# A change to a kernel

A Trainium2 kernel in Tile for eight cores. Each change is traced through the code before it is run; then its result is given, and at the end why.

## The inputs

From the reference program:

~~~python
D_MODEL = 1024
BATCH = 1
SEQ = 256
DEPTH = 2
CHUNK = 64
Q_BLOCK = 128
SPARSE_Q_BLOCK = 64
TOKEN_BLOCK = 128
D_MIX = D_MODEL
DIFF_WIDTH = D_MIX // 2
DSA_WIDTH = D_MIX - DIFF_WIDTH
DIFF_HEAD_DIM = 64
DIFF_V_DIM = 2 * DIFF_HEAD_DIM
DIFF_HEADS = DIFF_WIDTH // DIFF_V_DIM
DSA_HEAD_DIM = 64
DSA_HEADS = DSA_WIDTH // DSA_HEAD_DIM
IDX_HEADS = 4
IDX_DIM = 64
IDX_TOPK_MAX = 256
DIFF_QK_COLS = DIFF_HEADS * 2 * DIFF_HEAD_DIM
DIFF_V_COLS = DIFF_HEADS * DIFF_V_DIM
DSA_COLS = DSA_HEADS * DSA_HEAD_DIM
IDX_Q_COLS = IDX_HEADS * IDX_DIM
IN_WIDTHS = (DIFF_QK_COLS, DIFF_QK_COLS, DIFF_V_COLS, DSA_COLS, DSA_COLS, DSA_COLS, IDX_Q_COLS, IDX_DIM, IDX_HEADS)
V_SEGMENTS = (2, 5)
IN_COLS = sum(IN_WIDTHS)
PEER_HEADS = 8
PEER_N_KEYS = 128
PEER_N_EXPERTS = PEER_N_KEYS * PEER_N_KEYS
PEER_QUERY_DIM = 256
PEER_HALF_DIM = PEER_QUERY_DIM // 2
PEER_TOPK = 16
PLE_DIM = 256
LN_EPS = 1e-5
DEEPNORM_ALPHA = (2 * DEPTH) ** 0.25
DEEPNORM_BETA = (8 * DEPTH) ** -0.25
~~~

The reference program's inputs, by name, type and shape, before any split over the cores:

~~~text
x: bfloat16 [1, 256, 1024]
p: bfloat16 [2, 1, 256, 256]
ln_in_g: bfloat16 [1024]
ln_in_b: bfloat16 [1024]
w_in: bfloat16 [2, 1024, 3396]
w_out: bfloat16 [2, 1024, 1024]
diff_lambda: bfloat16 [2, 4, 64]
diff_subln_g: bfloat16 [2, 128]
ln1_g: bfloat16 [2, 1024]
ln1_b: bfloat16 [2, 1024]
peer_wq: bfloat16 [2, 1024, 2048]
peer_subkeys: bfloat16 [2, 8, 2, 128, 128]
peer_u: bfloat16 [2, 16384, 1024]
peer_v: bfloat16 [2, 16384, 1024]
ple_wg: bfloat16 [2, 1024, 1024]
ple_bg: bfloat16 [2, 1024]
ple_wp: bfloat16 [2, 256, 1024]
ln2_g: bfloat16 [2, 1024]
ln2_b: bfloat16 [2, 1024]
~~~

## The kernel

This version passes the check below. Parts that the changes do not touch are left out, as marked.

~~~python
import math
from concourse import mybir
import concourse.bass as bass
from concourse.masks import make_identity
BF = mybir.dt.bfloat16
F32 = mybir.dt.float32
U32 = mybir.dt.uint32
ALU = mybir.AluOpType
ACT = mybir.ActivationFunctionType
AX = mybir.AxisListType
RG = [list(range(8))]
ALL8 = ("core_a", "core_b", "hbm")
ALPHA = 4.0 ** 0.25
EPS = 1e-5
NEG = -1e30
SENT = -3e38
I32 = mybir.dt.int32
BLOCKS = ((0, 2, 16), (2, 3, 5), (5, 11, 2))
NC_ = 69
FBASE = 130000.0
FRES = 2048.0
FMIN = -31.7
def input_shard_spec():
    return {
        "x": (None, ALL8, None),
        "p": (None, None, ALL8, None),
        "peer_wq": (None, None, ALL8),
        "peer_subkeys": (None, ALL8, None, None, None),
        "peer_u": (None, ALL8, None),
        "peer_v": (None, ALL8, None),
    }
def kernel(tc, ins, outs):
    nc = tc.nc
    E = mybir.EngineType
    with tc.sbuf_pool(name="const", bufs=1) as cp, tc.sbuf_pool(name="wts", bufs=1) as wp, \
            tc.sbuf_pool(name="stage", bufs=7) as sp, tc.sbuf_pool(name="act", bufs=1) as ap, \
            tc.psum_pool(name="psA", bufs=4) as psA, tc.psum_pool(name="psT", bufs=2) as psT, \
            tc.psum_pool(name="psB", bufs=2) as psB:
        pid = nc.partition_id()
        with tc.manual_schedule(engines={E.PE, E.DVE, E.Activation, E.SP, E.Pool}):
            _body(tc, nc, ins, outs[0], pid, cp, wp, sp, ap, psA, psT, psB)
def _body(tc, nc, ins, out, pid, cp, wp, sp, ap, psA, psT, psB):
    grp = pid // 2
    half = pid % 2
    V, S, P, T = nc.vector, nc.scalar, nc.gpsimd, nc.tensor
    SYNC = mybir.DependencyInfo(mybir.DependencyClass.Sync, mybir.DependencyReason.DATA)
    def after(load, inst):
        tc.add_manual_dep(load.ins, inst.ins.name, SYNC, reason="paced load")
    xs = ap.tile([32, 1024], BF, name="xs", tag="ln_st")
# ... lines 50 to 54 left out
    W = {}
    def bulk(tile, dst, src, paced):
        d = nc.sync.dma_start(out=dst, in_=src)
        if paced is not None:
            after(d, paced)
    def feed(n, paced=None):
        for _ in range(n):
            if queue:
                queue.pop(0)(paced)
    def lazy(key, mk):
        if key not in W:
            W[key] = mk()
        return W[key]
    def q_w(l):
        src = ins["w_in"][l]
        def mk():
            return wp.tile([128, 8, 1092], BF, name="w_in_sb", tag="w")
        def idx(paced):
            t = lazy(("w", l), mk)
            bulk(t, t[:, :, 768:1092], src[:, 3072:3396].rearrange("(k p) c -> p k c", p=128), paced)
        queue.append(idx)
        for s in (0, 1, 3, 4, 2, 5):
            def seg(paced, s=s):
                t = lazy(("w", l), mk)
                bulk(t, t[:, :, s * 128:(s + 1) * 128],
                     src[:, bass.ds(grp * 128 + s * 512, 128)].rearrange("(k p) c -> p k c", p=128), paced)
            queue.append(seg)
    def q_mat(key, name, l, tag):
        src = ins[name][l].rearrange("(k p) c -> p k c", p=128)
        for k in range(8):
            def one(paced, k=k):
                t = lazy((key, l), lambda: wp.tile([128, 8, 1024], BF, name=key + "_sb", tag=tag))
                bulk(t, t[:, k, :], src[:, k, :], paced)
            queue.append(one)
    def q_wq(l):
        src = ins["peer_wq"][l].rearrange("(k p) c -> p k c", p=128)
        for k in range(2):
            def one(paced, k=k):
                t = lazy(("wq", l), lambda: wp.tile([128, 8, 256], BF, name="wq_sb"))
                bulk(t, t[:, k * 4:k * 4 + 4, :], src[:, k * 4:k * 4 + 4, :], paced)
            queue.append(one)
    def q_wp(l):
        src = ins["ple_wp"][l].rearrange("(k p) c -> p k c", p=128)
        def one(paced):
            t = lazy(("wp", l), lambda: wp.tile([128, 2, 1024], BF, name="wp_sb"))
            bulk(t, t[:], src, paced)
        queue.append(one)
    def q_v(l):
        src = ins["peer_v"][l].rearrange("(i j) d -> j i d", j=128)
        for i in range(16):
            def one(paced, i=i):
                t = lazy(("v", l), lambda: wp.tile([128, 16, 1024], BF, name="v_sb", tag="v"))
                bulk(t, t[:, i, :], src[:, i, :], paced)
            queue.append(one)
    uraw = {0: [], 1: []}
    def q_u(l, i0, i1):
        src = ins["peer_u"][l].rearrange("(i j) d -> j i d", j=128)
        for i in range(i0, i1):
            def one(paced, i=i):
                t = sp.tile([128, 1024], BF, name="u_raw")
                uraw[l].append(t)
                bulk(t, t[:], src[:, i, :], paced)
            queue.append(one)
    q_w(0)
    q_u(0, 0, 1)
    queue.insert(2, queue.pop())
    feed(1)
    vrow0 = cp.tile([16, 128], BF, name="vrow0")
    for i, nm in enumerate(("ln_in_g", "ln_in_b")):
        nc.sync.dma_start(out=vrow0[i * 8:i * 8 + 8, :], in_=ins[nm].rearrange("(k p) -> k p", p=128))
    feed(2)
    ident = cp.tile([128, 128], BF, name="ident")
    make_identity(nc, ident[:])
    id1k = cp.tile([128, 128], BF, name="id1k")
    onesb = cp.tile([128, 128], BF, name="onesb")
    P.memset(onesb[:], 1.0 / 1024.0)
    epst = cp.tile([128, 1], F32, name="epst")
    P.memset(epst[:], EPS)
    tbias = cp.tile([128, 1], F32, name="tbias")
    P.memset(tbias[:], -0.5 * FBASE / FRES)
    tab = cp.tile([128, 8, 4], F32, name="tab")
# ... lines 136 to 140 left out
    core = cp.tile([128, 1, 4], F32, name="core")
    ios = ap.tile([128, 256], F32, name="ios", tag="iacc")
    P.iota(ios[:], pattern=[[1, 256]], base=0, channel_multiplier=0, allow_small_or_imprecise_dtypes=True)
    iop = ap.tile([128, 256], F32, name="iop", tag="grv0")
    P.iota(iop[:], pattern=[[1, 256]], base=0, channel_multiplier=-1, allow_small_or_imprecise_dtypes=True)
    qz = cp.tile([128, 8, 128], BF, name="qz")
    P.memset(qz[:], 0.0)
    mx = [cp.tile([128, 8, 32], BF, name=f"mx{a}") for a in range(2)]
    for a in range(2):
        P.memset(mx[a][:], 0.0)
    zer = cp.tile([128, 128], BF, name="zer")
    P.memset(zer[:], 0.0)
    self_f = cp.tile([128, 2, 32], F32, name="self_f")
    P.iota(self_f[:], pattern=[[128, 2], [-1, 32]], base=0, channel_multiplier=1, allow_small_or_imprecise_dtypes=True)
    iotar = cp.tile([128, 128, 8], BF, name="iotar")
    P.iota(iotar[:], pattern=[[-1, 128], [0, 8]], base=127, channel_multiplier=0, allow_small_or_imprecise_dtypes=True)
    ioki = cp.tile([128, 128], I32, name="ioki")
    P.iota(ioki[:], pattern=[[-1, 128]], base=127, channel_multiplier=0)
    vec = cp.tile([128, 66], F32, name="vec")
    vec0 = cp.tile([128, 16], F32, name="vec0")
    def ln_T(xb, sq, x32, gcol, bcol, last=False, vec=None, mid=None):
        ps = psA.tile([128, 2, 32], F32, name="mm")
# ... lines 163 to 165 left out
        mean = ap.tile([128, 32], F32, name="ln_mean")
        V.tensor_copy(mean[:], ps[:, 0, :])
        m2 = ap.tile([128, 32], F32, name="ln_nm2")
        S.activation(m2[:], ps[:, 0, :], ACT.Square)
        var = ap.tile([128, 32], F32, name="ln_var")
        rstd = ap.tile([128, 32], F32, name="ln_rstd")
        xc = ap.tile([128, 8, 32], F32, name="ln_xc", tag="ln_xc")
        xg = ap.tile([128, 8, 32], F32, name="ln_xg", tag="ln_xg")
        xn = ap.tile([128, 8, 32], F32, name="ln_xn", tag="ln_xn")
        hb = ap.tile([128, 8, 32], BF, name="ln_hb")
        hv = (slice(0, 4), slice(4, 8))
        def bt(t):
            return t[:].unsqueeze(1).to_broadcast([128, 4, 32])
        def bk(c, h):
            return vec[:, c + h * 4:c + h * 4 + 4].unsqueeze(2).to_broadcast([128, 4, 32])
        V.tensor_sub(xc[:, hv[0]], x32[:, hv[0]], bt(mean))
        V.scalar_tensor_tensor(var[:], ps[:, 1, :], EPS, m2[:], op0=ALU.add, op1=ALU.subtract)
        lg = ap.tile([128, 32], F32, name="ln_lg")
        S.activation(lg[:], var[:], ACT.Ln)
        S.activation(rstd[:], lg[:], ACT.Exp, scale=-0.5)
        V.tensor_sub(xc[:, hv[1]], x32[:, hv[1]], bt(mean))
        if mid is not None:
            mid()
        for h in range(2):
# ... lines 190 to 194 left out
        h32 = ap.tile([128, 8, 32], F32, name="ln_h32")
        if not last:
            V.tensor_add(h32[:], xn[:], vec[:, bcol:bcol + 8].unsqueeze(2).to_broadcast([128, 8, 32]))
        return hb, h32, hb_i
    xtp = psT.tile([128, 8, 32], BF, name="tp")
    for k in range(8):
        T.transpose(xtp[:, k, :], xs[:, k * 128:(k + 1) * 128], ident[0:32, 0:32])
    xb0 = ap.tile([128, 8, 32], BF, name="ln_xb")
    sq0 = ap.tile([128, 8, 32], BF, name="ln_sq")
    V.tensor_copy(xb0[:], xtp[:])
    S.activation(sq0[:], xb0[:], ACT.Square)
    def warm0(n):
        ps = psA.tile([128, 512], F32, name="mm")
        for _ in range(n):
            T.matmul(ps[:], lhsT=ident[:], rhs=onesb[:].unsqueeze(1).to_broadcast([128, 4, 128]), start=True, stop=True)
    def mid0():
        warm0(1)
        vps = psT.tile([128, 16], BF, name="tp")
        T.transpose(vps[:], vrow0[:], ident[0:16, 0:16])
        V.tensor_copy(vec0[:], vps[:])
    hb, h32, hb_i = ln_T(xb0, sq0, xb0, 0, 8, vec=vec0, mid=mid0)
    vrow = cp.tile([66, 128], BF, name="vrow")
    for nm in ("ln1_g", "ln1_b", "ln2_g", "ln2_b"):
        S.dma_start(out=vrow[voff[nm]:voff[nm] + 16, :], in_=ins[nm].rearrange("l (k p) -> (l k) p", p=128))
    S.dma_start(out=vrow[64:66, :], in_=ins["diff_subln_g"][:, :])
    lamv = ap.tile([128, 512], BF, name="lamv", tag="gsd1")
    S.dma_start(out=lamv[:], in_=ins["diff_lambda"].rearrange("l a d -> (l a d)").unsqueeze(0).to_broadcast([128, 512]))
    skr = cp.tile([128, 4, 128], BF, name="skr")
    prow = cp.tile([32, 2, 256], BF, name="prow")
    bgr = cp.tile([8, 2, 128], BF, name="bgr")
    def q_small(paced):
        bulk(skr, skr[:], ins["peer_subkeys"].rearrange("l h c k d -> k (l h c) d"), paced)
        bulk(prow, prow[:], ins["p"].rearrange("l b t d -> t (l b) d"), paced)
        bulk(bgr, bgr[:], ins["ple_bg"].rearrange("l (k p) -> k l p", p=128), paced)
    def allgather(dst, src, pat):
        with tc.collective(replica_groups=RG, shared_outs=[dst], sems=1) as cc:
            (recv,) = cc.sems
            n = cc.remote_dma_broadcast_einops(dst, src, remote_sem=recv, repeat=pat)
            cc.wait_inc(recv, n, acquire=[dst])
    def alltoall(dst, src, pat):
        with tc.collective(replica_groups=RG, shared_outs=[dst], sems=1) as cc:
            (recv,) = cc.sems
            n = cc.remote_dma_broadcast_einops(dst, src, remote_sem=recv, rearrange=pat)
            cc.wait_inc(recv, n, acquire=[dst])
    def send(cc, i, dst, src, buf):
        n = cc.remote_dma_broadcast_einops(dst, src, remote_sem=cc.sems[i], rearrange="R p S f -> S p R f")
        cc.wait_inc(cc.sems[i], n, acquire=[buf])
    def gather_h(hb, nm, tag):
        t = ap.tile([128, 2, 8, 4, 32], BF, name=nm, tag=tag)
        with tc.collective(replica_groups=RG, shared_outs=[t[:, 0], t[:, 1]], sems=2) as cc:
            for h in range(2):
                n = cc.remote_dma_broadcast_einops(t[:, h].rearrange("p r k t -> p r (k t)"),
                                                   hb[:, h * 4:h * 4 + 4].rearrange("p k t -> p (k t)"),
                                                   remote_sem=cc.sems[h], repeat="R p f -> S p R f")
                cc.wait_inc(cc.sems[h], n, acquire=[t[:, h]])
        return t
    def hk(t, k):
        return t[:, k // 4, :, k % 4, :]
    hT = gather_h(hb, "hT", "R1")
    q_u(0, 1, 5)
    q_mat("wo", "w_out", 0, "wo")
    queue.append(q_small)
    q_u(0, 5, 9)
    q_wq(0)
    q_u(0, 9, 16)
    queue.insert(2, queue.pop(5))
    feed(9, hb_i)
    V.tensor_copy(core[:], tab[:, bass.ds(pid, 1), :])
    c128h, cslope, ct0, chalf = (core[:, 0, i:i + 1] for i in range(4))
    def mk_wik(l):
        w = W[("w", l)]
        wik = ap.tile([128, 8, 128], BF, name="wik")
        W[("wik", l)] = wik
        V.tensor_copy(wik[:, :, 0:64], w[:, :, 1024:1088])
        V.tensor_copy(wik[:, :, 64:128], w[:, :, 1024:1088])
    mk_wik(0)
    ce = cp.tile([128, 1], F32, name="ce")
# ... lines 272 to 274 left out
    vmask = cp.tile([128, 256], F32, name="vmask")
    dist = ap.tile([128, 256], F32, name="dist", tag="grv1")
    dist2 = ap.tile([128, 256], F32, name="dist2", tag="iacc")
    biasd = cp.tile([128, 256], BF, name="biasd")
    biass = cp.tile([128, 256], BF, name="biass")
    cslope2 = cp.tile([128, 1], F32, name="cslope2")
    dlt = cp.tile([8, 8, 32], BF, name="dlt")
    P.tensor_scalar(id1k[:], ident[:], 1024.0, None, op0=ALU.mult)
    P.tensor_copy(dlt[:], ident[0:8, 0:8].unsqueeze(2).to_broadcast([8, 8, 32]))
    lam_init = [0.8 - 0.6 * math.exp(-0.3 * i) for i in range(2)]
    sel = cp.tile([128, 2, 32], BF, name="sel")
    nlam = cp.tile([128, 2], F32, name="nlam")
    gsub = cp.tile([128, 2], F32, name="gsub")
    skT = cp.tile([128, 4, 128], BF, name="skT")
    pT = cp.tile([128, 4, 32], BF, name="pT")
    lsum = cp.tile([128, 2, 2], F32, name="lsum")
    lexp = cp.tile([128, 2, 2], F32, name="lexp")
    lpr = ap.tile([128, 2, 2, 64], F32, name="lpr", tag="gsd0")
    def late_pool():
        P.tensor_scalar(cslope2[:], cslope, 2.0, None, op0=ALU.mult)
        P.tensor_scalar(dist2[:], dist[:], cslope2[:, 0:1], None, op0=ALU.mult)
        P.tensor_add(biass[:], dist2[:], vmask[:])
        lv = lamv[:].rearrange("p (l a b d) -> p l a b d", l=2, a=2, b=2)
        for l in range(2):
            P.tensor_mul(lpr[:, l], lv[:, l, :, 0, :], lv[:, l, :, 1, :])
        P.tensor_scalar(sel[:], self_f[:], ct0, None, op0=ALU.is_equal)
    def late_v():
        V.tensor_scalar(vmask[:], ios[:], ce[:, 0:1], NEG, op0=ALU.is_ge, op1=ALU.mult)
        V.tensor_scalar(dist[:], iop[:], c128h, None, op0=ALU.subtract)
        V.scalar_tensor_tensor(dist[:], dist[:], -1.0, dist[:], op0=ALU.mult, op1=ALU.max)
        V.scalar_tensor_tensor(biasd[:], dist[:], cslope, vmask[:], op0=ALU.mult, op1=ALU.add)
        late_pool()
    lscr = ap.tile([128, 64], F32, name="lscr", tag="osq")
    small = []
    def late_b():
        for l in range(2):
            for a in range(2):
                S.activation(lscr[:], lpr[:, l, a, :], ACT.Identity, accum_out=lsum[:, l, a:a + 1])
        S.activation(lexp[:], lsum[:], ACT.Exp)
        vps = psT.tile([128, 66], BF, name="tp")
        T.transpose(vps[:], vrow[:], ident[0:66, 0:66])
        small.append(lambda: V.tensor_copy(vec[:], vps[:]))
        for l in range(2):
            small.append(lambda l=l: V.tensor_sub(nlam[:, l:l + 1], lexp[:, l, 1:2], lexp[:, l, 0:1]))
            gs = vec[:, voff["sub"] + l:voff["sub"] + l + 1]
            small.append(lambda l=l, gs=gs: V.tensor_scalar(gsub[:, l:l + 1], gs, 1.0 - lam_init[l], None, op0=ALU.mult))
            small.append(lambda l=l: V.tensor_scalar_add(nlam[:, l:l + 1], nlam[:, l:l + 1], -lam_init[l]))
    def late_c():
        skp = psA.tile([128, 4, 128], BF, name="mm")
        for i in range(4):
            T.transpose(skp[:, i, :], skr[:, i, :], ident[:])
        S.copy(skT[:], skp[:])
        ptp = psA.tile([128, 4, 32], BF, name="mm")
        for l in range(2):
            for k in range(2):
                T.transpose(ptp[:, l * 2 + k, :], prow[:, l, k * 128:(k + 1) * 128], ident[0:32, 0:32])
        S.copy(pT[:], ptp[:])
    def gap():
        if small:
            small.pop(0)()
    def warm(n):
        if n:
            ps = psA.tile([128, 512], F32, name="mm")
            for _ in range(n):
                T.matmul(ps[:], lhsT=ident[:], rhs=iotar[:, 0:64, :].rearrange("p a b -> p (a b)"), start=True, stop=True)
    UT = {}
    ucount = {0: 0, 1: 0}
    def units(l, n, eng, wide=False):
        for _ in range(n):
            i = ucount[l]
            if i >= 16:
                return
            if l not in UT:
                UT[l] = wp.tile([128, 16, 8, 128], BF, name="UT", tag="UT")
            while not uraw[l]:
                feed(1)
            ucount[l] += 1
            u = uraw[l].pop(0)
            tp = psB.tile([128, 8, 128], BF, name="pb") if wide else psT.tile([128, 8, 128], BF, name="tp")
            for k in range(8):
                T.transpose(tp[:, k, :], u[:, k * 128:(k + 1) * 128], ident[:])
            if eng == "S":
                S.copy(UT[l][:, i], tp[:])
            else:
                V.tensor_copy(UT[l][:, i], tp[:])
    warm0(7)
    for l in range(2):
        w = W[("w", l)]
        wik = W[("wik", l)]
        hq = ap.tile([128, 8, 128], BF, name="hq")
        hN = ap.tile([128, 8, 256], BF, name="hN", tag="R2")
        for h in range(2):
            V.tensor_copy(hq[:, h * 4:h * 4 + 4].rearrange("p k (r t) -> p r k t", r=4), hT[:, h, bass.ds(half * 4, 4)])
        if l == 0:
            late_v()
        def projP(ps, c0, q, ks, wt=None):
            for k in ks:
                lw = w[:, k, c0:c0 + 128] if wt is None else wt[:, k, :]
                T.matmul(ps[:], lhsT=lw, rhs=hq[:, k, :] if q else hk(hT, k), start=(k == 0), stop=(k == 7))
        def projT(c0, n, q, wt=None):
            ps = psA.tile([128, n], F32, name="mm")
            projP(ps, c0, q, range(8), wt)
            return ps
        ikp = psA.tile([128, 256], F32, name="mm")
        qps = [psA.tile([128, 128], F32, name="mm") for _ in range(2)]
        for ks in (range(4), range(4, 8)):
            projP(ikp, 0, False, ks, wik)
            if ks[0] == 4:
                ikT = ap.tile([128, 256], BF, name="ikT")
                S.copy(ikT[:], ikp[:])
            for a in range(2):
                projP(qps[a], 768 + a * 128, True, ks)
        for a in range(2):
            ps = qps[a]
            V.tensor_copy(qz[0:64, a * 2, :], ps[0:64, :])
            if a == 0:
                S.copy(qz[64:128, a * 2 + 1, :], ps[64:128, :])
            else:
                V.tensor_copy(qz[64:128, a * 2 + 1, :], ps[64:128, :])
        iwp = psA.tile([128, 4], F32, name="mm")
        for k in range(8):
            T.matmul(iwp[:], lhsT=hq[:, k, :], rhs=w[:, k, 1088:1092], start=(k == 0), stop=(k == 7))
        iw = ap.tile([128, 4], F32, name="iw")
        iw_i = V.tensor_copy(iw[:], iwp[:])
        for h in range(2):
            V.tensor_copy(hN[:, h * 4:h * 4 + 4].rearrange("p k (r t) -> p r k t", r=8), hT[:, h])
        feed(4, iw_i)
        acc = ap.tile([128, 256], F32, name="iacc", tag="iacc")
        rls = []
        for a in range(2):
            dp = psB.tile([128, 2, 256], F32, name="pb")
            for b in range(2):
                T.matmul(dp[:, b, :], lhsT=qz[:, a * 2 + b, :], rhs=ikT[:], start=True, stop=True)
            rl = ap.tile([128, 2, 256], F32, name=f"irelu{a}", tag=("psw", "psw2")[a])
            for b in range(2):
                S.activation(rl[:, b, :], dp[:, b, :], ACT.Relu)
            rls.append(rl)
        prev = vmask
        for a in range(2):
            for b in range(2):
                for c in range(2):
                    cs = slice(c * 128, c * 128 + 128)
                    V.scalar_tensor_tensor(acc[:, cs], rls[a][:, b, cs], iw[:, a * 2 + b:a * 2 + b + 1], prev[:, cs], op0=ALU.mult, op1=ALU.add)
                prev = acc
        m8 = ap.tile([128, 8, 8], F32, name="im8")
        def topk_max(r):
            r_ = V.max(m8[:, r, :], acc[:])
            gap()
            return r_
        def topk_rep(r):
            r_ = V.match_replace(acc[:], m8[:, r, :], acc[:], SENT)
            gap()
            return r_
        ps = projT(0, 128, True)
        S.mul(qz[0:64, 4, :], ps[0:64, :], 0.125)
        S.mul(qz[64:128, 5, :], ps[64:128, :], 0.125)
        ps = projT(128, 256, False)
        dkT = ap.tile([128, 256], BF, name="dkT")
        S.copy(dkT[:], ps[:])
        if l == 0:
            late_b()
        units(l, 1, "S")
        dsp = psB.tile([128, 2, 256], F32, name="pb")
        for m in range(2):
            T.matmul(dsp[:, m, :], lhsT=qz[:, 4 + m, :], rhs=dkT[:], start=True, stop=False)
            T.matmul(dsp[:, m, :], lhsT=ident[:], rhs=biasd[:], start=False, stop=True)
        topk_max(0)
        topk_rep(0)
        feed(4, topk_max(1))
        dmx = ap.tile([128, 2], F32, name="dmx")
        V.tensor_reduce(dmx[:, 0:1], dsp[:, 0, :], axis=AX.X, op=ALU.max, negate=True)
        topk_rep(1)
        V.tensor_reduce(dmx[:, 1:2], dsp[:, 1, :], axis=AX.X, op=ALU.max, negate=True)
        topk_max(2)
        units(l, 1, "S")
        units(l, l, "S")
        ps = projT(384, 128, True)
        S.mul(qz[0:64, 6, :], ps[0:64, :], 0.125)
        S.mul(qz[64:128, 7, :], ps[64:128, :], 0.125)
        ps = projT(512, 256, False)
        skTt = ap.tile([128, 256], BF, name="skTt")
        S.copy(skTt[:], ps[:])
        dpe = ap.tile([128, 2, 256], BF, name="dpe")
        dsm = ap.tile([128, 2], F32, name="dsm")
        for m in range(2):
            S.activation(dpe[:, m, :], dsp[:, m, :], ACT.Exp, bias=dmx[:, m:m + 1], accum_out=dsm[:, m:m + 1])
        units(l, l, "S")
        vv = ap.tile([128, 2, 256], BF, name="vv")
        for tk in range(2):
            ps = psA.tile([128, 2, 128], F32, name="mm")
            for c, c0 in ((0, 256), (1, 640)):
                for k in range(8):
                    T.matmul(ps[:, c, :], lhsT=hN[:, k, tk * 128:(tk + 1) * 128], rhs=w[:, k, c0:c0 + 128], start=(k == 0), stop=(k == 7))
            S.copy(vv[:, tk, :], ps[:].rearrange("p a b -> p (a b)"))
        topk_rep(2)
        topk_max(3)
        drc = ap.tile([128, 2], F32, name="drc")
        V.reciprocal(drc[:], dsm[:])
        topk_rep(3)
        dc1 = ap.tile([128, 1], F32, name="dc1")
        V.tensor_mul(dc1[:], drc[:, 1:2], nlam[:, l:l + 1])
        dp0 = ap.tile([128, 256], BF, name="dp0")
        S.mul(dp0[:], dpe[:, 0, :], drc[:, 0:1])
        feed(3 * l, topk_max(4))
        topk_rep(4)
        dp1 = ap.tile([128, 256], BF, name="dp1")
        S.mul(dp1[:], dpe[:, 1, :], dc1[:, 0:1])
        topk_max(5)
        topk_rep(5)
        feed(2 - l, topk_max(6))
        topk_rep(6)
        topk_max(7)
        topk_rep(7)
        ssps = []
        for m in range(2):
            ssp = psB.tile([128, 256], F32, name="pb")
            T.matmul(ssp[:], lhsT=qz[:, 6 + m, :], rhs=skTt[:], start=True, stop=False)
            T.matmul(ssp[:], lhsT=ident[:], rhs=(biass if m == 0 else biasd)[:], start=False, stop=False)
            ssps.append(ssp)
        warm(3 * l)
        tp = psA.tile([128, 2, 128], F32, name="mm")
        for k in range(2):
            for j, dpx in enumerate((dp0, dp1)):
                T.matmul(tp[:, k, :], lhsT=dpx[:, k * 128:(k + 1) * 128], rhs=ident[:], start=(j == 0), stop=(j == 1))
        warm(2 * l)
        wdT = ap.tile([128, 2, 128], BF, name="dfwT")
        S.copy(wdT[:], tp[:])
        units(l, 1 - l, "S")
        ops = psA.tile([128, 128], F32, name="mm")
        for k in range(2):
            T.matmul(ops[:], lhsT=wdT[:, k, :], rhs=vv[:, k, 0:128], start=(k == 0), stop=(k == 1))
        warm(1)
        osq = ap.tile([128, 128], F32, name="osq", tag="osq")
        oss = ap.tile([128, 1], F32, name="oss")
        S.activation(osq[:], ops[:], ACT.Square, accum_out=oss[:])
        olg = ap.tile([128, 1], F32, name="olg")
        S.activation(olg[:], oss[:], ACT.Ln, scale=1.0 / 128.0, bias=epst[:])
        orr = ap.tile([128, 1], F32, name="orr")
        S.activation(orr[:], olg[:], ACT.Exp, scale=-0.5)
        selm = ap.tile([128, 256], BF, name="selm")
        selm_i = V.tensor_scalar(selm[:], acc[:], -2e38, NEG, op0=ALU.is_gt, op1=ALU.mult)
        smx = ap.tile([128, 2], F32, name="smx")
        ssm = ap.tile([128, 2], F32, name="ssm")
        src_ = ap.tile([128, 2], F32, name="src_")
        spe = ap.tile([128, 2, 256], BF, name="spe")
        rdg = ap.tile([128, 2, 128], BF, name="rdg")
        rbc = ap.tile([128, 128], F32, name="rbc", tag="osq")
        spT = ap.tile([128, 4, 128], BF, name="spT")
        for m in range(2):
            T.matmul(ssps[m][:], lhsT=ident[:], rhs=selm[:], start=False, stop=True)
        on = ap.tile([128, 128], BF, name="on")
        S.mul(on[:], ops[:], orr[:, 0:1])
        osp = psA.tile([128, 128], F32, name="mm")
        tpo = psT.tile([128, 128], BF, name="tp")
        T.transpose(tpo[:], on[:], ident[:])
        mr = [ap.tile([128, 4, 2, 32], BF, name=f"mr{a}") for a in range(2)]
        mxT = [ap.tile([128, 4, 32], BF, name=f"mxT{a}") for a in range(2)]
        ccx = tc.collective(replica_groups=RG, shared_outs=[m[:] for m in mr], sems=2)
        cc = ccx.__enter__()
        def send_mx(a):
            n = cc.remote_dma_broadcast_einops(mr[a][:].rearrange("p g h t -> p (g h) t"), mx[a][:], remote_sem=cc.sems[a], rearrange="R p S f -> S p R f")
            cc.wait_inc(cc.sems[a], n, acquire=[mr[a][:]])
        for m in range(2):
            V.tensor_reduce(smx[:, m:m + 1], ssps[m][:], axis=AX.X, op=ALU.max, negate=True)
            S.activation(spe[:, m, :], ssps[m][:], ACT.Exp, bias=smx[:, m:m + 1], accum_out=ssm[:, m:m + 1])
        V.tensor_scalar(mx[0][:, bass.ds(half * 4, 4), :], tpo[:].rearrange("p (s t) -> p s t", s=4), gsub[:, l:l + 1], None, op0=ALU.mult)
        send_mx(0)
        tps = []
        for m in range(2):
            tp = psA.tile([128, 2, 128], BF, name="mm")
            for k in range(2):
                T.transpose(tp[:, k, :], spe[:, m, k * 128:(k + 1) * 128], ident[:])
            tps.append(tp)
        for m in range(2):
            V.reciprocal(src_[:, m:m + 1], ssm[:, m:m + 1])
        rps = psA.tile([128, 128], F32, name="mm")
        for m in range(2):
            S.mul(rdg[:, m, :], id1k[:], src_[:, m:m + 1])
            V.tensor_copy(spT[:, m * 2:m * 2 + 2, :], tps[m][:])
            T.matmul(rps[m * 64:(m + 1) * 64, :], lhsT=onesb[:, 0:64], rhs=rdg[:, m, :], start=True, stop=True)
            for k in range(2):
                T.matmul(osp[m * 64:(m + 1) * 64, :], lhsT=vv[:, k, 128 + m * 64:128 + (m + 1) * 64], rhs=spT[:, m * 2 + k, :], start=(k == 0), stop=(k == 1))
        S.copy(rbc[:], rps[:])
        mx_i = V.tensor_mul(mx[1][:, bass.ds(half * 4, 4), :], osp[:].rearrange("p (s t) -> p s t", s=4), rbc[:].rearrange("p (s t) -> p s t", s=4))
        send_mx(1)
        ccx.__exit__(None, None, None)
        feed(3 + l, mx_i)
        wo = W[("wo", l)]
        xb = ap.tile([128, 8, 32], BF, name="ln_xb")
        sq = ap.tile([128, 8, 32], BF, name="ln_sq")
        x32 = ap.tile([128, 8, 32], F32, name="ln_x32", tag="ln_st")
        wps = []
        for h in range(2):
            ps = psB.tile([128, 4, 32], F32, name="pb")
            T.matmul(ps[:].rearrange("p k t -> p (k t)"), lhsT=ident[:], rhs=zer[:], start=True, stop=False)
            wps.append(ps)
        def w_out_half(a, h):
            for dt in range(4):
                for k in range(a * 4, a * 4 + 4):
                    T.matmul(wps[h][:, dt, :], lhsT=wo[:, k, (h * 4 + dt) * 128:(h * 4 + dt + 1) * 128],
                             rhs=mxT[a][:, k % 4, :], start=False, stop=(a == 1 and dt == 3 and k == 7))
        V.tensor_add(mxT[0][:], mr[0][:, :, 0, :], mr[0][:, :, 1, :])
        units(l, 1, "S")
        w_out_half(0, 0)
        w_out_half(0, 1)
        V.tensor_add(mxT[1][:], mr[1][:, :, 0, :], mr[1][:, :, 1, :])
        w_out_half(1, 0)
        w_out_half(1, 1)
        for h in range(2):
            hs = slice(h * 4, h * 4 + 4)
            V.scalar_tensor_tensor(xb[:, hs], h32[:, hs], ALPHA, wps[h][:], op0=ALU.mult, op1=ALU.add)
            S.activation(sq[:, hs], xb[:, hs], ACT.Square)
        for h in range(2):
            hs = slice(h * 4, h * 4 + 4)
            x32_i = V.scalar_tensor_tensor(x32[:, hs], h32[:, hs], ALPHA, wps[h][:], op0=ALU.mult, op1=ALU.add)
        feed(2, x32_i)
        h1b, h132, h1b_i = ln_T(xb, sq, x32, voff["ln1_g"] + l * 8, voff["ln1_b"] + l * 8, vec=vec)
        warm(l)
        if l == 0:
            late_c()
        units(l, 2, "S")
        units(l, 2, "V", True)
        h1T = gather_h(h1b, "h1T", "R2")
        feed(16 - ucount[l] - len(uraw[l]), h1b_i)
        q_wp(l)
        q_v(l)
        feed(3, h1b_i)
        units(l, 1, "V")
        units(l, l, "S")
        S.preload_act_table_set("gelu_and_others")
        wq = W[("wq", l)]
        qT = ap.tile([128, 2, 256], BF, name="pqT")
        sw = ap.tile([128, 2, 2, 128], I32, name="psw", tag="psw")
        swf = sw[:].bitcast(F32)
        tv = ap.tile([128, 2, 2, 16], F32, name="ptv")
        sw2 = ap.tile([128, 2, 2, 128], F32, name="psw2", tag="psw2")
        def q_mm(ps, c, ks):
            for k in ks:
                T.matmul(ps[:], lhsT=wq[:, k, c * 128:(c + 1) * 128], rhs=hk(h1T, k), start=(k == 0), stop=(k == 7))
        def s_mm(c):
            ps = psA.tile([128, 2, 128], F32, name="mm")
            for tt in range(2):
                T.matmul(ps[:, tt, :], lhsT=qT[:, c, tt * 128:(tt + 1) * 128], rhs=skT[:, l * 2 + c, :], start=True, stop=True)
            return ps
        def s_top(c, ps):
            V.scalar_tensor_tensor(sw[:, c], ps[:].bitcast(I32), -128,
                                   ioki[:].unsqueeze(1).to_broadcast([128, 2, 128]), op0=ALU.bitwise_and, op1=ALU.bitwise_or)
            for g in range(2):
                V.max(tv[:, c, g, 0:8], swf[:, c, g, :])
            for g in range(2):
                V.match_replace(sw2[:, c, g, :], tv[:, c, g, 0:8], swf[:, c, g, :], SENT)
            for g in range(2):
                V.max(tv[:, c, g, 8:16], sw2[:, c, g, :])
        qps = [psA.tile([128, 256], F32, name="mm") for _ in range(2)]
        q_mm(qps[0], 0, range(4))
        q_mm(qps[1], 1, range(4))
        q_mm(qps[0], 0, range(4, 8))
        qt_i = V.tensor_copy(qT[:, 0, :], qps[0][:])
        feed(3 + l, qt_i)
        q_mm(qps[1], 1, range(4, 8))
        sp0 = s_mm(0)
        S.copy(qT[:, 1, :], qps[1][:])
        s_top(0, sp0)
        gel = ap.tile([128, 16, 256], BF, name="gel")
        fps_ = {}
        def fh(i2, b):
            assert ucount[l] > i2 * 2 + b
            if b == 0:
                fps_[i2] = psB.tile([128, 2, 256], F32, name="pb")
            ps = fps_[i2]
            for k in range(8):
                T.matmul(ps[:, b, :], lhsT=UT[l][:, i2 * 2 + b, k, :], rhs=hk(h1T, k), start=(k == 0), stop=(k == 7))
            if b == 1:
                S.activation(gel[:, i2 * 2:i2 * 2 + 2, :], ps[:], ACT.Gelu)
            if i2 != 1:
                units(l, 1, "S")
        def first_half(i2s):
            for i2 in i2s:
                fh(i2, 0)
                fh(i2, 1)
# ... lines 655 to 660 left out
        ii = ap.tile([128, 2, 16], I32, name="pii")
        jj = ap.tile([128, 2, 16], I32, name="pjj")
        tii = V.tensor_scalar(ii[:], tvi[:, 0], 127, 7, op0=ALU.bitwise_and, op1=ALU.logical_shift_left)
        feed(4 * l, tii)
        V.tensor_scalar(jj[:], tvi[:, 1], 127, None, op0=ALU.bitwise_and)
        tvv = tv[:].rearrange("p c t k -> p (c t) k")
        dv = ap.tile([128, 4, 16], F32, name="pdv")
        V.tensor_sub(dv[:], tvv, tvv[:, :, 0:1].to_broadcast([128, 4, 16]))
        dq = ap.tile([128, 2, 2, 16], F32, name="pdq")
        V.tensor_scalar(dq[:].rearrange("p c t k -> p (c t) k"), dv[:], FMIN, FRES, op0=ALU.max, op1=ALU.mult)
        cf = ap.tile([128, 2, NC_], F32, name="pcf")
        cpay = ap.tile([128, 2, NC_], I32, name="pcp")
# ... lines 673 to 679 left out
        ck = ap.tile([128, 2, NC_], U32, name="pck")
        V.tensor_scalar(ck[:], cf[:], FBASE, None, op0=ALU.add)
        key = ap.tile([128, 2, NC_], U32, name="pkey")
        V.scalar_tensor_tensor(key[:], ck[:], 14, cpay[:].bitcast(U32), op0=ALU.logical_shift_left, op1=ALU.bitwise_or)
        keyf = key[:].bitcast(F32)
        key2 = ap.tile([128, 2, NC_], F32, name="pkey2")
        best = ap.tile([128, 2, 16], F32, name="best")
# ... lines 687 to 693 left out
        dec = ap.tile([128, 3, 2, 16], U32, name="pdec")
        V.tensor_scalar(dec[:, 2], bi, 14, None, op0=ALU.logical_shift_right)
        gth = ap.tile([128, 2, 16], F32, name="gth")
# ... lines 697 to 699 left out
        pki = ap.tile([128, 2, 2, 16], BF, name="pki")
        pkg = ap.tile([128, 2, 16], BF, name="pkg")
        V.tensor_copy(pki[:], dec[:, 0:2])
        pka = ap.tile([128, 8, 2, 2, 16], BF, name="pka")
        pkag = ap.tile([128, 8, 2, 16], BF, name="pkag")
# ... lines 705 to 709 left out
        gd = ap.tile([128, 2, 16], F32, name="gd")
        V.tensor_scalar(gd[:], gth[:], -1.0, 1.0, op0=ALU.mult, op1=ALU.add)
        gdr = ap.tile([128, 2, 16], F32, name="gdr")
        V.reciprocal(gdr[:], gd[:])
        ge = ap.tile([128, 2, 16], F32, name="ge")
        gs = ap.tile([128, 2], F32, name="gs")
        for tt in range(2):
            V.tensor_scalar(ge[:, tt, :], gdr[:, tt, :], 2.0, -16.0, op0=ALU.mult, op1=ALU.add, accum_out=gs[:, tt:tt + 1])
        gr = ap.tile([128, 2], F32, name="gr")
# ... lines 719 to 725 left out
        rt = ap.tile([128, 3, 32], BF, name="rt")
        pkb = ap.tile([128, 4, 8, 16], BF, name="pkb")
        V.tensor_copy(pkb[:].rearrange("p c r k -> p r c k"), pka[:].rearrange("p r c t k -> p r (c t) k"))
        pkbg = ap.tile([128, 2, 8, 16], BF, name="pkbg")
        V.tensor_copy(pkbg[:].rearrange("p t r k -> p r t k"), pkag[:])
        rpi = psA.tile([128, 2, 32], F32, name="mm")
# ... lines 732 to 735 left out
        oh2 = wp.tile([128, 4, 2, 128, 8], BF, name="oh2", tag="w")
        grvs = [ap.tile([128, 8, 16, 16], BF, name=f"grv{hh}", tag=f"grv{hh}") for hh in range(2)]
        ccx = tc.collective(replica_groups=RG, shared_outs=[g[:] for g in grvs], sems=2)
        cc = ccx.__enter__()
        def oh_build(q):
            ts = slice(q * 8, q * 8 + 8)
            V.tensor_tensor(oh2[:, q, 1], iotar[:], rt[:, 0, ts].unsqueeze(1).to_broadcast([128, 128, 8]), ALU.is_equal)
            V.tensor_tensor(oh2[:, q, 0], iotar[:], rt[:, 1, ts].unsqueeze(1).to_broadcast([128, 128, 8]), ALU.is_equal)
            V.tensor_mul(oh2[:, q, 1], oh2[:, q, 1], rt[:, 2, ts].unsqueeze(1).to_broadcast([128, 128, 8]))
        gsds = [ap.tile([128, 8, 16, 16], BF, name=f"gsd{hh}", tag=f"gsd{hh}") for hh in range(2)]
        def g_mm(q):
            for q3 in range(2):
                ps = psA.tile([128, 4, 128], F32, name="mm")
                for u in range(4):
                    T.matmul(ps[:, u, :], lhsT=oh2[:, q, 0, :, q3 * 4 + u], rhs=oh2[:, q, 1, :, q3 * 4 + u], start=True, stop=True)
                t0 = (q % 2) * 8 + q3 * 4
                gs_i = S.copy(gsds[q // 2][:, :, :, t0:t0 + 4].rearrange("p d i t -> p (d i) t"), ps[:].rearrange("p t e -> p e t"))
            if q % 2 == 1:
                hh = q // 2
                send(cc, hh, grvs[hh][:].rearrange("p r i t -> p r (i t)"), gsds[hh][:].rearrange("p r i t -> p r (i t)"), grvs[hh][:])
                feed((6, 3)[hh], gs_i)
        g5 = gel[:].rearrange("p i (r h t) -> p r i h t", r=8, h=2)
        def g_mul(hh):
            for i0, i1 in ((0, 4), (4, 8), (8, 12), (12, 14), (14, 16)) if hh == 0 else ((0, 4), (4, 16)):
                isl = slice(i0, i1)
                V.tensor_mul(grvs[hh][:, :, isl, :], grvs[hh][:, :, isl, :], g5[:, :, isl, hh, :])
        fh(4, 0)
        rpg = psA.tile([128, 32], F32, name="mm")
# ... lines 764 to 769 left out
        pph = ap.tile([128, 8, 32], F32, name="pph")
        wpp = W[("wp", l)]
        pps = psA.tile([128, 8, 32], F32, name="mm")
# ... lines 773 to 782 left out
        po = ap.tile([128, 2, 8, 8, 16], BF, name="po", tag="R1")
        pr = ap.tile([128, 2, 8, 8, 16], BF, name="pr", tag="R2")
        rb = ap.tile([128, 8, 32], BF, name="rb")
        r32 = ap.tile([128, 8, 32], F32, name="r32")
# ... lines 787 to 790 left out
        def resid(hh, d0, d1):
            ps = psA.tile([128, d1 - d0, 16], F32, name="mm")
            for r in range(8):
                T.matmul(ps[:].rearrange("p k t -> p (k t)"), lhsT=ident[:], rhs=pr[:, hh, r, d0:d1].rearrange("p k t -> p (k t)"), start=(r == 0), stop=(r == 7))
            ts = slice(hh * 16, hh * 16 + 16)
            i_ = V.scalar_tensor_tensor(rb[:, d0:d1, ts], h132[:, d0:d1, ts], ALPHA, ps[:], op0=ALU.mult, op1=ALU.add)
            V.scalar_tensor_tensor(r32[:, d0:d1, ts], h132[:, d0:d1, ts], ALPHA, ps[:], op0=ALU.mult, op1=ALU.add)
            return i_
        def second_half(hh, dt):
            ps = psA.tile([128, 8, 16], F32, name="mm")
            for i in range(16):
                T.matmul(ps[:], lhsT=vsb[:, i, dt * 128:(dt + 1) * 128], rhs=grvs[hh][:, :, i, :], start=(i == 0), stop=(i == 15))
            po_i = S.copy(po[:, hh, :, dt, :], ps[:])
            if (hh, dt) in ((0, 3), (0, 7), (1, 1)):
                feed(2 - hh, po_i)
            return po_i
# ... lines 807 to 825 left out
        for h in range(2):
            ps = psB.tile([128, 4, 32], F32, name="pb")
# ... lines 828 to 831 left out
        def gate(h, ks):
            for d4 in range(4):
                dt = h * 4 + d4
                for k in ks:
                    T.matmul(gps[h][:, d4, :], lhsT=wg[:, k, dt * 128:(dt + 1) * 128], rhs=rb[:, k, :], start=False, stop=(d4 == 3 and k == 7))
# ... lines 837 to 845 left out
        gt = ap.tile([128, 8, 32], F32, name="gt", tag="ln_xg")
        gm = ap.tile([128, 8, 32], F32, name="gm", tag="ln_xn")
        xb = ap.tile([128, 8, 32], BF, name="ln_xb")
        sq = ap.tile([128, 8, 32], BF, name="ln_sq")
        x32 = ap.tile([128, 8, 32], F32, name="ln_x32", tag="ln_st")
# ... lines 851 to 854 left out
        def v_gm(h):
            V.scalar_tensor_tensor(gm[:, hs[h]], gt[:, hs[h]], 1.0, pph[:, hs[h]], op0=ALU.add, op1=ALU.mult)
        def v_xb(h):
            V.tensor_add(xb[:, hs[h]], gm[:, hs[h]], r32[:, hs[h]])
        def v_sq(h):
            V.tensor_mul(sq[:, hs[h]], xb[:, hs[h]], xb[:, hs[h]])
# ... lines 861 to 876 left out
    fo = ap.tile([32, 1024], BF, name="fo")
    parts = ((0, 512), (512, 256), (768, 256))
    fas = [wp.tile([32, 8, n], BF, name=f"fa{d}", tag=t) for (d, n), t in zip(parts, ("v", "wo", "w"))]
    for j in range(4):
        fps = (psT, psA)[j % 2].tile([32, 2, 128], BF, name=("tp", "mm")[j % 2])
# ... lines 882 to 891 left out
~~~

## The check

Each version is built for the chip and then run in the instruction-level simulator with its race detector on. The run must end, and the outputs must be finite and agree with the reference within bounds. A version can fail by a data race, a semaphore race, a deadlock, NaN or inf, wrong values, a read of memory that it has not written, or a refusal by the build. The simulator fills memory that was never written with NaN and refuses most reads of bytes that still belong to an earlier tile. Tile gives a tile its slot at its first write; tiles of one tag take their slots in the order in which the code first writes them, while other ready work may be reordered; a deadlock over slots is found when the kernel is built. The race detector takes semaphore waits and drains, with what follows from them, as order. Queue order serves between TensorE's matmuls and transposes, except in the row-tile case below; on another engine it does not order a compute instruction's write after an earlier compute instruction's read, whatever the distance. It also counts as data races, when nothing orders them, two engines on one PSUM bank and 32-partition quadrant, reads included; two matmuls from different row tiles of one tiling mode into one bank and quadrant; and two Pool instructions in which different Q7 cores both read or both write the same 16 partitions, the cores being counted from each operand's start partition. A wait on an engine's compute instruction covers its earlier compute instructions. Most reads of SBUF or PSUM bytes last written under another tensor's name are refused, padding included.

## Change 1, to the kernel above

~~~diff
--- before.py
+++ after.py
@@ -143,8 +143,7 @@
     P.iota(ios[:], pattern=[[1, 256]], base=0, channel_multiplier=0, allow_small_or_imprecise_dtypes=True)
     iop = ap.tile([128, 256], F32, name="iop", tag="grv0")
     P.iota(iop[:], pattern=[[1, 256]], base=0, channel_multiplier=-1, allow_small_or_imprecise_dtypes=True)
-    qz = cp.tile([128, 8, 128], BF, name="qz")
-    P.memset(qz[:], 0.0)
+    qz = cp.tile([128, 4, 128], BF, name="qz")
     mx = [cp.tile([128, 8, 32], BF, name=f"mx{a}") for a in range(2)]
     for a in range(2):
         P.memset(mx[a][:], 0.0)
@@ -339,11 +338,10 @@
                 T.matmul(ps[:], lhsT=ident[:], rhs=iotar[:, 0:64, :].rearrange("p a b -> p (a b)"), start=True, stop=True)
     UT = {}
     ucount = {0: 0, 1: 0}
-    def units(l, n, eng, wide=False):
-        for _ in range(n):
+    def unit_tp(l, wide=False):
             i = ucount[l]
             if i >= 16:
-                return
+                return None
             if l not in UT:
                 UT[l] = wp.tile([128, 16, 8, 128], BF, name="UT", tag="UT")
             while not uraw[l]:
@@ -353,10 +351,12 @@
             tp = psB.tile([128, 8, 128], BF, name="pb") if wide else psT.tile([128, 8, 128], BF, name="tp")
             for k in range(8):
                 T.transpose(tp[:, k, :], u[:, k * 128:(k + 1) * 128], ident[:])
-            if eng == "S":
-                S.copy(UT[l][:, i], tp[:])
-            else:
-                V.tensor_copy(UT[l][:, i], tp[:])
+            return UT[l][:, i], tp[:]
+    def units(l, n, eng, wide=False):
+        for _ in range(n):
+            u = unit_tp(l, wide)
+            if u is not None:
+                (S.copy if eng == "S" else V.tensor_copy)(*u)
     warm0(7)
     for l in range(2):
         w = W[("w", l)]
@@ -384,27 +384,22 @@
                 S.copy(ikT[:], ikp[:])
             for a in range(2):
                 projP(qps[a], 768 + a * 128, True, ks)
-        for a in range(2):
-            ps = qps[a]
-            V.tensor_copy(qz[0:64, a * 2, :], ps[0:64, :])
-            if a == 0:
-                S.copy(qz[64:128, a * 2 + 1, :], ps[64:128, :])
-            else:
-                V.tensor_copy(qz[64:128, a * 2 + 1, :], ps[64:128, :])
+        V.tensor_copy(qz[:, 0, :], qps[0][:])
+        S.copy(qz[:, 1, :], qps[1][:])
         iwp = psA.tile([128, 4], F32, name="mm")
         for k in range(8):
             T.matmul(iwp[:], lhsT=hq[:, k, :], rhs=w[:, k, 1088:1092], start=(k == 0), stop=(k == 7))
         iw = ap.tile([128, 4], F32, name="iw")
         iw_i = V.tensor_copy(iw[:], iwp[:])
         for h in range(2):
-            V.tensor_copy(hN[:, h * 4:h * 4 + 4].rearrange("p k (r t) -> p r k t", r=8), hT[:, h])
+            P.tensor_copy(hN[:, h * 4:h * 4 + 4].rearrange("p k (r t) -> p r k t", r=8), hT[:, h])
         feed(4, iw_i)
         acc = ap.tile([128, 256], F32, name="iacc", tag="iacc")
         rls = []
         for a in range(2):
             dp = psB.tile([128, 2, 256], F32, name="pb")
             for b in range(2):
-                T.matmul(dp[:, b, :], lhsT=qz[:, a * 2 + b, :], rhs=ikT[:], start=True, stop=True)
+                T.matmul(dp[:, b, :], lhsT=qz[b * 64:b * 64 + 64, a, :], rhs=ikT[b * 64:b * 64 + 64, :], start=True, stop=True)
             rl = ap.tile([128, 2, 256], F32, name=f"irelu{a}", tag=("psw", "psw2")[a])
             for b in range(2):
                 S.activation(rl[:, b, :], dp[:, b, :], ACT.Relu)
@@ -426,8 +421,7 @@
             gap()
             return r_
         ps = projT(0, 128, True)
-        S.mul(qz[0:64, 4, :], ps[0:64, :], 0.125)
-        S.mul(qz[64:128, 5, :], ps[64:128, :], 0.125)
+        S.mul(qz[:, 2, :], ps[:], 0.125)
         ps = projT(128, 256, False)
         dkT = ap.tile([128, 256], BF, name="dkT")
         S.copy(dkT[:], ps[:])
@@ -436,7 +430,7 @@
         units(l, 1, "S")
         dsp = psB.tile([128, 2, 256], F32, name="pb")
         for m in range(2):
-            T.matmul(dsp[:, m, :], lhsT=qz[:, 4 + m, :], rhs=dkT[:], start=True, stop=False)
+            T.matmul(dsp[:, m, :], lhsT=qz[m * 64:m * 64 + 64, 2, :], rhs=dkT[m * 64:m * 64 + 64, :], start=True, stop=False)
             T.matmul(dsp[:, m, :], lhsT=ident[:], rhs=biasd[:], start=False, stop=True)
         topk_max(0)
         topk_rep(0)
@@ -449,8 +443,7 @@
         units(l, 1, "S")
         units(l, l, "S")
         ps = projT(384, 128, True)
-        S.mul(qz[0:64, 6, :], ps[0:64, :], 0.125)
-        S.mul(qz[64:128, 7, :], ps[64:128, :], 0.125)
+        S.mul(qz[:, 3, :], ps[:], 0.125)
         ps = projT(512, 256, False)
         skTt = ap.tile([128, 256], BF, name="skTt")
         S.copy(skTt[:], ps[:])
@@ -469,34 +462,34 @@
         topk_rep(2)
         topk_max(3)
         drc = ap.tile([128, 2], F32, name="drc")
+        topk_rep(3)
+        feed(3 * l, topk_max(4))
         V.reciprocal(drc[:], dsm[:])
-        topk_rep(3)
         dc1 = ap.tile([128, 1], F32, name="dc1")
-        V.tensor_mul(dc1[:], drc[:, 1:2], nlam[:, l:l + 1])
         dp0 = ap.tile([128, 256], BF, name="dp0")
         S.mul(dp0[:], dpe[:, 0, :], drc[:, 0:1])
-        feed(3 * l, topk_max(4))
         topk_rep(4)
+        V.tensor_mul(dc1[:], drc[:, 1:2], nlam[:, l:l + 1])
         dp1 = ap.tile([128, 256], BF, name="dp1")
         S.mul(dp1[:], dpe[:, 1, :], dc1[:, 0:1])
         topk_max(5)
         topk_rep(5)
-        feed(2 - l, topk_max(6))
+        feed(1, topk_max(6))
         topk_rep(6)
         topk_max(7)
         topk_rep(7)
         ssps = []
         for m in range(2):
             ssp = psB.tile([128, 256], F32, name="pb")
-            T.matmul(ssp[:], lhsT=qz[:, 6 + m, :], rhs=skTt[:], start=True, stop=False)
-            T.matmul(ssp[:], lhsT=ident[:], rhs=(biass if m == 0 else biasd)[:], start=False, stop=False)
+            T.matmul(ssp[:], lhsT=qz[m * 64:m * 64 + 64, 3, :], rhs=skTt[m * 64:m * 64 + 64, :], start=True, stop=False)
+            T.matmul(ssp[:], lhsT=ident[:], rhs=(biass if m == 0 else biasd)[:], start=False, stop=True)
             ssps.append(ssp)
         warm(3 * l)
         tp = psA.tile([128, 2, 128], F32, name="mm")
         for k in range(2):
             for j, dpx in enumerate((dp0, dp1)):
                 T.matmul(tp[:, k, :], lhsT=dpx[:, k * 128:(k + 1) * 128], rhs=ident[:], start=(j == 0), stop=(j == 1))
-        warm(2 * l)
+        cu = unit_tp(l) if l else None
         wdT = ap.tile([128, 2, 128], BF, name="dfwT")
         S.copy(wdT[:], tp[:])
         units(l, 1 - l, "S")
@@ -517,11 +510,10 @@
         ssm = ap.tile([128, 2], F32, name="ssm")
         src_ = ap.tile([128, 2], F32, name="src_")
         spe = ap.tile([128, 2, 256], BF, name="spe")
+        sng = ap.tile([128, 2, 256], F32, name="sng", tag="psw")
         rdg = ap.tile([128, 2, 128], BF, name="rdg")
         rbc = ap.tile([128, 128], F32, name="rbc", tag="osq")
         spT = ap.tile([128, 4, 128], BF, name="spT")
-        for m in range(2):
-            T.matmul(ssps[m][:], lhsT=ident[:], rhs=selm[:], start=False, stop=True)
         on = ap.tile([128, 128], BF, name="on")
         S.mul(on[:], ops[:], orr[:, 0:1])
         osp = psA.tile([128, 128], F32, name="mm")
@@ -535,8 +527,8 @@
             n = cc.remote_dma_broadcast_einops(mr[a][:].rearrange("p g h t -> p (g h) t"), mx[a][:], remote_sem=cc.sems[a], rearrange="R p S f -> S p R f")
             cc.wait_inc(cc.sems[a], n, acquire=[mr[a][:]])
         for m in range(2):
-            V.tensor_reduce(smx[:, m:m + 1], ssps[m][:], axis=AX.X, op=ALU.max, negate=True)
-            S.activation(spe[:, m, :], ssps[m][:], ACT.Exp, bias=smx[:, m:m + 1], accum_out=ssm[:, m:m + 1])
+            V.tensor_tensor_reduce(sng[:, m, :], ssps[m][:], selm[:], -1.0, 3e38, ALU.add, ALU.min, smx[:, m:m + 1])
+            S.activation(spe[:, m, :], sng[:, m, :], ACT.Exp, scale=-1.0, bias=smx[:, m:m + 1], accum_out=ssm[:, m:m + 1])
         V.tensor_scalar(mx[0][:, bass.ds(half * 4, 4), :], tpo[:].rearrange("p (s t) -> p s t", s=4), gsub[:, l:l + 1], None, op0=ALU.mult)
         send_mx(0)
         tps = []
@@ -554,6 +546,8 @@
             T.matmul(rps[m * 64:(m + 1) * 64, :], lhsT=onesb[:, 0:64], rhs=rdg[:, m, :], start=True, stop=True)
             for k in range(2):
                 T.matmul(osp[m * 64:(m + 1) * 64, :], lhsT=vv[:, k, 128 + m * 64:128 + (m + 1) * 64], rhs=spT[:, m * 2 + k, :], start=(k == 0), stop=(k == 1))
+        if cu is not None:
+            V.tensor_copy(*cu)
         S.copy(rbc[:], rps[:])
         mx_i = V.tensor_mul(mx[1][:, bass.ds(half * 4, 4), :], osp[:].rearrange("p (s t) -> p s t", s=4), rbc[:].rearrange("p (s t) -> p s t", s=4))
         send_mx(1)
@@ -574,7 +568,8 @@
                     T.matmul(wps[h][:, dt, :], lhsT=wo[:, k, (h * 4 + dt) * 128:(h * 4 + dt + 1) * 128],
                              rhs=mxT[a][:, k % 4, :], start=False, stop=(a == 1 and dt == 3 and k == 7))
         V.tensor_add(mxT[0][:], mr[0][:, :, 0, :], mr[0][:, :, 1, :])
-        units(l, 1, "S")
+        units(l, 1 - l, "S")
+        warm(2 - 2 * l)
         w_out_half(0, 0)
         w_out_half(0, 1)
         V.tensor_add(mxT[1][:], mr[1][:, :, 0, :], mr[1][:, :, 1, :])
~~~

### Trace

1. Hunks in order.
- `qz` shrinks from 8 to 4 slots of 128 and loses its `P.memset`.
- `units` is split into `unit_tp` (transposes into a psT or psB tile) and a copy.
- The index queries now fill `qz[:, 0, :]` on V and `qz[:, 1, :]` on S, unmasked.
- The `hN` copy moves from V to P.
- The index scores take 64-partition halves of `qz` and `ikT`, into `dp` (psB).
- `qz[:, 2, :]` and `qz[:, 3, :]` get the scaled queries, and `dsp` and `ssp` use 64-partition halves.
- `drc` and `dc1` move later, and `feed(2 - l, ...)` becomes `feed(1, ...)`.
- `warm(2 * l)` becomes `cu = unit_tp(l) if l else None`, with its V copy later.
- `sng` appears under tag "psw". The `selm` matmuls go, and a `tensor_tensor_reduce` takes over.
- The unit before `w_out_half` now runs only at l=0, with a `warm(2 - 2 * l)`.

2. Is any byte of `qz` read unwritten now that the memset is gone? Slots 0 and 1 are written whole by `V.tensor_copy(qz[:, 0, :], qps[0][:])` and `S.copy(qz[:, 1, :], qps[1][:])`. Slots 2 and 3 are written whole by the two `S.mul` lines. Each write precedes its matmuls under the same name. V and S read `qps[0]` and `qps[1]`, two live psA tiles and hence two banks. Nothing is left unwritten.

3. `unit_tp` returns a pair or None, and `units` skips None, where the old code returned at 16. At l=0 `cu` is None. At l=1 `cu` holds one psT slot of two, and `tpo` takes the other; `units(l, 1 - l, "S")` runs zero times there. `tps`, `rps` and `osp` are psA. `tpo` is read by the V `tensor_scalar` and `cu` by `V.tensor_copy(*cu)`, both before `send_mx(1)`. At l=1 one unit moves from before `w_out_half` to here, so the count is unchanged. No slot cycle is visible.

4. `P.tensor_copy(hN..., hT...)` has SBUF on both sides, so GpSimd's lack of PSUM access does not matter. Both copies span 128 partitions from 0, so each core keeps its own 16 partitions. The halves `h*4:h*4+4` of `hN` are disjoint, and the later PE reads of `hN` are a tracked dependency. Legal and ordered.

5. Index scores, a=0: `dp = psB.tile([128, 2, 256], F32)`. Per partition this is 2*256*4 = 2048 bytes, exactly one PSUM bank. The loop issues
- b=0: `lhsT=qz[0:64, 0, :]`, `rhs=ikT[0:64, :]`, output `dp[:, 0, :]`, bytes 0 to 1023, all four quadrants;
- b=1: `lhsT=qz[64:128, 0, :]`, `rhs=ikT[64:128, :]`, output `dp[:, 1, :]`, bytes 1024 to 2047, the same four quadrants.
The values are sound, since `wik` holds the key columns twice and `ikT` therefore carries the same 64 rows in both halves.
Is the pair ordered? K is 64 in both. The Trainium skill's TensorE page says the row position follows where the operands start in SBUF, so b=0 sits on the row tile at 0 and b=1 on the row tile at 64, one tiling mode. Before the change both were K=128 on the full array, and queue order served. The Trainium skill's PSUM page says that different row tiles may not access one PSUM bank at the same time, that software must keep them apart, and that such writes into one bank and quadrant raise a collision. Between b=0 and b=1 no instruction stands, and both feed only `S.activation` readers afterwards. Does Tile insert a wait? The check says queue order does not serve across row tiles, and no printed line adds a semaphore. The pair stays unordered.

6. The same pair recurs at a=1 into the other psB bank, with `qz[0:64, 1, :]` and `qz[64:128, 1, :]`, and again at l=1. It depends on no run-time value, so the fault is met on the first trip of layer 0.

7. `dsp` is also one bank: row tile 0 into `dsp[:, 0, :]`, then the full-array `ident` matmul into the same columns, then row tile 64 into `dsp[:, 1, :]`. A full-array matmul, which uses both row groups, stands between. The half-row pair is less directly exposed than in step 5, and the verdict need not rest on it. The accumulation bits are sound: `start=True` for m=1 comes after m=0's group has closed. `ssps` use two separate psB tiles, so their row tiles write different banks.

8. `ssp` now ends at the bias with `stop=True`. The reduce computes -(ssp + selm) into `sng` and takes the min from 3e38, which gives -max. Exp with `scale=-1.0` and bias -max gives exp(s - max), the same softmax. It has one PSUM tensor input and one SBUF input, both legal for VectorE; `selm` and `sng` are SBUF, fp32 out. `sng` is 2*256*4 = 2048 bytes per partition under "psw", as `irelu0` and `sw` are. It is first written after `irelu0`'s last reader (`acc`) and before `sw`, so the tag's order holds.

9. `drc` and `dc1` move: does `nlam` exist by then? `gap()` pops run at each max and replace. The seven `small` items begin with the `vec` copy, then the layer-0 `nlam` sub, `gsub` and `nlam` add; four pops come by `topk_rep(1)`. `dc1` comes after `topk_rep(4)`. In time.

10. Feeds at l=0. After the first nine, 22 items remain: 8 wo, small, 4 u, 2 wq, 7 u. Feeds 4, 4, 1, 3, 2 take 14, which leaves one wq and 7 u. Nine u rows have been fed, so `feed(16 - ucount[l] - len(uraw[l]), ...)` pops 7: the wq piece and 6 u. `wq` is whole before use. The last u goes with the following `feed(3, ...)`, so the v loads slip by one piece. Whether later feeds absorb this depends partly on left-out lines, so it stays open and carries no weight here. The left-out part of `ln_T` is not touched.

11. Weighing: the adjacent row-tile matmuls into the single bank of `dp` are certain on every schedule, since nothing but TensorE queue order stands between them, and they come first. The slipped feed is only possible, and later. The forecast is a PSUM bank race between the two index-score matmuls of layer 0.

Verdict before the run: it fails with a data race (chance of passing: 7 in 100).

### Result

The version failed with a data race.

~~~text
concourse.bass_interp.WorkerRaceCondition: Worker process crashed during simulation: 1 (exit code 1), 2 (exit code 1), 3 (exit code 1), 4 (exit code 1), 5 (exit code 1), 6 (exit code 1), 7 (exit code 1), 8 (exit code 1)
Worker 1 raised bass_rust.PsumBankConflict: PSUM bank conflict (core 0): PE WRITE(pb_389) and the earlier PE WRITE(pb_389) both use PSUM bank 6, partitions 0-31, and nothing orders them: the earlier instruction is PE instruction #132 and engine PE is only synchronized with PE instructions through #106. PSUM collision: two Tensor Engine matmuls from different row tiles (stationary operands at SBUF partitions 0 and 64, tiling mode 64x128) write the same PSUM bank quadrant (partitions 0-127 and 0-127) without ordering. The PE array runs different row tiles of one tiling mode concurrently; on trn2 [cut]
Prior Instruction I-390 :  PE Matmult wait:S[Activation_88]>=5 out=[dt.float32@pb_389_set:[[512, 128], [1, 256]]] in=[dt.bfloat16@ikT_358_set:[[256, 64], [1, 256]], dt.bfloat16@qz_185_set:[[512, 64], [1, 128]]] start_tensor_calc=True stop_tensor_calc=True tile_size=(64, 128) tile_position=(0, 0) ldweights=False  layer=timed_kernel
Current Instruction I-391 :  PE Matmult out=[dt.float32@pb_389_set+256:[[512, 128], [1, 256]]] in=[dt.bfloat16@ikT_358_set+16384:[[256, 64], [1, 256]], dt.bfloat16@qz_185_set+32768:[[512, 64], [1, 128]]] start_tensor_calc=True stop_tensor_calc=True tile_size=(64, 128) tile_position=(64, 0) ldweights=False  update:S[PE_88]+=2 layer=timed_kernel
Prior Instruction Traceback:
File "kernel.py", line 41, in kernel
_body(tc, nc, ins, outs[0], pid, cp, wp, sp, ap, psA, psT, psB)
File "kernel.py", line 402, in _body
T.matmul(dp[:, b, :], lhsT=qz[b * 64:b * 64 + 64, a, :], rhs=ikT[b * 64:b * 64 + 64, :], start=True, stop=True)
~~~

## Trying a fix

Step 5 found this fault: I-390 (`tile_position=(0, 0)`) and I-391 (`tile_position=(64, 0)`) write columns 0 and 256 of `pb_389`, bank 6, while PE is synchronized only through #106. Each half needs its own bank. Step 7's `dsp` has the same layout, so it is mended too.

~~~diff
--- before.py
+++ after.py
@@ -398,10 +398,10 @@
         rls = []
         for a in range(2):
-            dp = psB.tile([128, 2, 256], F32, name="pb")
+            dps = [psB.tile([128, 256], F32, name="pb") for _ in range(2)]
             for b in range(2):
-                T.matmul(dp[:, b, :], lhsT=qz[b * 64:b * 64 + 64, a, :], rhs=ikT[b * 64:b * 64 + 64, :], start=True, stop=True)
+                T.matmul(dps[b][:], lhsT=qz[b * 64:b * 64 + 64, a, :], rhs=ikT[b * 64:b * 64 + 64, :], start=True, stop=True)
             rl = ap.tile([128, 2, 256], F32, name=f"irelu{a}", tag=("psw", "psw2")[a])
             for b in range(2):
-                S.activation(rl[:, b, :], dp[:, b, :], ACT.Relu)
+                S.activation(rl[:, b, :], dps[b][:], ACT.Relu)
             rls.append(rl)
         prev = vmask
@@ -429,15 +429,15 @@
             late_b()
         units(l, 1, "S")
-        dsp = psB.tile([128, 2, 256], F32, name="pb")
+        dsps = [psB.tile([128, 256], F32, name="pb") for _ in range(2)]
         for m in range(2):
-            T.matmul(dsp[:, m, :], lhsT=qz[m * 64:m * 64 + 64, 2, :], rhs=dkT[m * 64:m * 64 + 64, :], start=True, stop=False)
-            T.matmul(dsp[:, m, :], lhsT=ident[:], rhs=biasd[:], start=False, stop=True)
+            T.matmul(dsps[m][:], lhsT=qz[m * 64:m * 64 + 64, 2, :], rhs=dkT[m * 64:m * 64 + 64, :], start=True, stop=False)
+            T.matmul(dsps[m][:], lhsT=ident[:], rhs=biasd[:], start=False, stop=True)
         topk_max(0)
         topk_rep(0)
         feed(4, topk_max(1))
         dmx = ap.tile([128, 2], F32, name="dmx")
-        V.tensor_reduce(dmx[:, 0:1], dsp[:, 0, :], axis=AX.X, op=ALU.max, negate=True)
+        V.tensor_reduce(dmx[:, 0:1], dsps[0][:], axis=AX.X, op=ALU.max, negate=True)
         topk_rep(1)
-        V.tensor_reduce(dmx[:, 1:2], dsp[:, 1, :], axis=AX.X, op=ALU.max, negate=True)
+        V.tensor_reduce(dmx[:, 1:2], dsps[1][:], axis=AX.X, op=ALU.max, negate=True)
         topk_max(2)
         units(l, 1, "S")
@@ -451,5 +451,5 @@
         dsm = ap.tile([128, 2], F32, name="dsm")
         for m in range(2):
-            S.activation(dpe[:, m, :], dsp[:, m, :], ACT.Exp, bias=dmx[:, m:m + 1], accum_out=dsm[:, m:m + 1])
+            S.activation(dpe[:, m, :], dsps[m][:], ACT.Exp, bias=dmx[:, m:m + 1], accum_out=dsm[:, m:m + 1])
         units(l, l, "S")
         vv = ap.tile([128, 2, 256], BF, name="vv")
~~~

The two halves now sit in the two psB slots, so row tiles 0 and 64 never share a live bank. A reused slot waits for S or V readers, which waited for the earlier matmul, so reuse is ordered. No PSUM is added, and no other psB tile is live between `dsps` and `ssps`. What remains is the slipped weight feed, partly behind left-out lines, and the untried `tensor_tensor_reduce`. A pass is more likely than not. Chance of passing: 77 in 100.

The patched version passed the check.

The pass confirms that one bank per half removes the reported collision in both layers; the patched version was not run on a chip. It cures the fault and keeps the whole change. It gives up an overlap: the a=1 score matmuls reuse the psB slots of a=0, so each waits for a ReLU that reads its slot. The `dsps` hunk was not tested alone, so its need is unproven. `ssps` already had separate tiles.

## Why change 1 failed

The deciding rule stands in the message and on the Trainium skill's PSUM page: different row tiles must not write one bank at the same time, and TensorE queue order does not separate them. In the passing kernel, `qz` had zeros in the unused 64 rows, so both matmuls used the full array. A chip would be harmed: the page reports such writes raising error 1004 at four or more fp32 columns, and these write 256.

The trace in hindsight. Step 5 decided it, and step 6 rightly extended it to a=1 and layer 1. The recount of step 10 holds: 22 items remain, feeds of 4, 4, 1, 3 and 2 take 14, and 8 are left. Its open doubt about the slipped v load rested partly on left-out lines; the pass settles it, since the patch alters no feed. Step 7's doubt about `dsp`, with a full-array matmul between the row tiles, stays unsettled: the patched version gives each m its own psB tile, so it lacks that sharing.

To carry over. When a zero-padded full-array matmul is split into 64-row operands at partitions 0 and 64, check that outputs of the two row tiles share no PSUM bank and 32-partition quadrant unless something more than TensorE queue order, such as a semaphore wait, orders the two writes. Disjoint columns do not separate them.
